# A change to a kernel

A Trainium2 kernel in Tile. Each change is traced through the code before it is run; then its result is given, and at the end why.

## The inputs

From the reference program:

~~~python
D_MODEL = 2048
BATCH = 1
SEQ = 128
DEPTH = 1
DEC_BATCH = 1
DEC_SEQ = 128
PAST_LEN = 128
GRID_W = 64
HEAD_DIM = 128
A_HEADS = 8
A_KV_HEADS = 2
A_GROUP = A_HEADS // A_KV_HEADS
A_WINDOW = 128
BLOCK = 128
B_HEADS = 8
NA_ROWS_MAX = 8
NA_COLS = 16
D_FF = 4 * D_MODEL
ROPE_THETA = 10000.0
EPS = 1e-6
NEG = -1e30
Q_BLOCK = 128
A_Q = A_HEADS * HEAD_DIM
A_KV = A_KV_HEADS * HEAD_DIM
B_QKV = B_HEADS * HEAD_DIM
SPLIT_POINTS = (A_Q, A_Q + A_KV, A_Q + 2 * A_KV, A_Q + 2 * A_KV + B_QKV,
                A_Q + 2 * A_KV + 2 * B_QKV, A_Q + 2 * A_KV + 3 * B_QKV,
                A_Q + 2 * A_KV + 3 * B_QKV + D_MODEL)
IN_WIDTH = A_Q + 2 * A_KV + 3 * B_QKV + 2 * D_MODEL
SCALE = HEAD_DIM ** -0.5
kernel_name = "hybrid_dit_window_gqa_natten_prefix_step"
_drawn_inputs = setup_inputs
def setup_inputs(seed: int = 0) -> dict:
    key = jax.random.key(seed)
    ks = jax.random.split(key, 24)
    f32 = jnp.float32
    def nrm(k, shape, scale):
        return jax.random.normal(k, shape, f32) * scale
    return {
        "x_prompt": nrm(ks[0], (BATCH, SEQ, D_MODEL), 1.0),
        "x_sample": nrm(ks[1], (DEC_BATCH, DEC_SEQ, D_MODEL), 1.0),
        "cache_a_k": nrm(ks[2], (DEC_BATCH, DEPTH, PAST_LEN, A_KV_HEADS, HEAD_DIM), 1.0),
        "cache_a_v": nrm(ks[3], (DEC_BATCH, DEPTH, PAST_LEN, A_KV_HEADS, HEAD_DIM), 1.0),
        "cache_b_k": nrm(ks[4], (DEC_BATCH, DEPTH, PAST_LEN, B_HEADS, HEAD_DIM), 1.0),
        "cache_b_v": nrm(ks[5], (DEC_BATCH, DEPTH, PAST_LEN, B_HEADS, HEAD_DIM), 1.0),
        "c": nrm(ks[6], (DEC_BATCH, D_MODEL), 1.0),
        "c_ctx": nrm(ks[7], (D_MODEL,), 1.0),
        "norm1_w": 1.0 + nrm(ks[8], (DEPTH, D_MODEL), 0.01),
        "norm2_w": 1.0 + nrm(ks[9], (DEPTH, D_MODEL), 0.01),
        "w_ada": nrm(ks[10], (DEPTH, D_MODEL, 6 * D_MODEL), D_MODEL ** -0.5),
        "b_ada": nrm(ks[11], (DEPTH, 6 * D_MODEL), 0.01),
        "w_in": nrm(ks[12], (DEPTH, D_MODEL, IN_WIDTH), D_MODEL ** -0.5),
        "q_norm_a": 1.0 + nrm(ks[13], (DEPTH, HEAD_DIM), 0.01),
        "k_norm_a": 1.0 + nrm(ks[14], (DEPTH, HEAD_DIM), 0.01),
        "q_norm_b": 1.0 + nrm(ks[15], (DEPTH, HEAD_DIM), 0.01),
        "k_norm_b": 1.0 + nrm(ks[16], (DEPTH, HEAD_DIM), 0.01),
        "sink_a": nrm(ks[17], (DEPTH, A_HEADS), 0.5),
        "rpb_b": nrm(ks[18], (DEPTH, B_HEADS, 2 * NA_ROWS_MAX - 1, 2 * NA_COLS - 1), 0.1),
        "w_br_a": nrm(ks[19], (DEPTH, A_Q, D_MODEL), A_Q ** -0.5),
        "w_br_b": nrm(ks[20], (DEPTH, B_QKV, D_MODEL), B_QKV ** -0.5),
        "w_out": nrm(ks[21], (DEPTH, D_MODEL, D_MODEL), D_MODEL ** -0.5),
        "w_up": nrm(ks[22], (DEPTH, D_MODEL, D_FF), D_MODEL ** -0.5),
        "w_down": nrm(ks[23], (DEPTH, D_FF, D_MODEL), D_FF ** -0.5),
    }
def setup_inputs(seed=0):
    import zlib
    import numpy as np
    out = dict(_drawn_inputs(seed))
    spreads = {}
    factors = {'cache_a_k': 2.736,
     'norm1_w': 6.395,
     'norm2_w': 32.191,
     'b_ada': 3.235,
     'q_norm_a': 8.0,
     'k_norm_a': 5.731,
     'q_norm_b': 8.0,
     'k_norm_b': 5.521,
     'sink_a': 8.0,
     'rpb_b': 8.0,
     'cache_a_v': 8.0,
     'cache_b_k': 8.0,
     'cache_b_v': 8.0}
    for name, (base, spread) in spreads.items():
        noise = np.random.default_rng([zlib.crc32(name.encode()), seed]).standard_normal(out[name].shape)
        drawn = base * np.exp(spread * noise) if base else spread * noise
        out[name] = __import__('jax').numpy.asarray(drawn.astype(out[name].dtype))
    for name, factor in factors.items():
        out[name] = (out[name] * factor).astype(out[name].dtype)
    return out
~~~

## The kernel

This version passes the check below. Parts that the changes do not touch are left out, as marked.

~~~python
from contextlib import ExitStack
import numpy as np
import concourse.bass as bass
import concourse.tile as tile
from concourse import mybir
from concourse._compat import with_exitstack
from concourse.masks import make_identity
F32 = mybir.dt.float32
F32R = mybir.dt.float32r
BF16 = mybir.dt.bfloat16
AF = mybir.ActivationFunctionType
OP = mybir.AluOpType
AX = mybir.AxisListType
P = 128
D = 2048
KC = D // P
HD = 128
NH = 8
GRID_W = 64
NA_COLS = 16
DFF = 8192
EPS = 1e-6
NEG = -1e30
SCALE = HD ** -0.5
GEN = 48
JOB_GAP = 5
JOB_AT = (0, 1, 3, 6, 8)
POST_AT = {("kvA", 0): -3, ("qA", 0): 0, ("qA", 1): 3, ("kB", 0): 6, ("qB", 0): 9, ("kB", 1): 13, ("qB", 1): 17}
LA = 4
T_AT = (4, 4)
PREP_IN = (4, 6)
LA_OUT = {3: 3, 4: 2, 5: 2, 6: 2, 7: 2, 8: 2}
RL = 4
SS_AT = (56,60,64,68,136,140,146,150)
FB_DVE = 8
DOT_RATE = ((44, 0.5), (52, 1.15), (72, 0.6), (88, 1.4), (112, 1.0), (120, 1.45), (152, 0.95), (168, 1.1))
DOT_G2 = 8, 3.2
PIECES = [[2 * i, 2 * i + 1] for i in range(8)]
CHUNKS = [2, 2, 2, 4, 6]
ADA_AT = [None, 3, 11, 18, 23, 29, 34, 39]
XS_AT = {1: 6, 2: 15, 3: 26}
COL = {"qA": 0, "kvA": 1024, "qB": 1536, "kB": 2560, "vB": 3584, "gA": 4608, "gB": 6656}
@with_exitstack
def tile_hybrid_step(ctx: ExitStack, tc: tile.TileContext, a):
    nc = tc.nc
    ctx.enter_context(tc.manual_schedule())
    cp = ctx.enter_context(tc.tile_pool(name="consts", bufs=1))
    gp = ctx.enter_context(tc.tile_pool(name="gen", bufs=GEN))
    sp = ctx.enter_context(tc.tile_pool(name="small", bufs=6))
    pacc = ctx.enter_context(tc.tile_pool(name="pacc", bufs=4, space=bass.MemoryType.PSUM))
    paux = ctx.enter_context(tc.tile_pool(name="paux", bufs=4, space=bass.MemoryType.PSUM))
    act, dve, pe, pool, sync = nc.scalar, nc.vector, nc.tensor, nc.gpsimd, nc.sync
    def G(name, dt=F32):
        return gp.tile([P, 1024], dt, name=name, tag="g")
    def SM(n, name):
        return sp.tile([P, 32], F32, name=name, tag="s", bufs=14)[:, :n]
    def bank(name, pool_=None):
        return (pool_ or paux).tile([P, 512], F32, name=name, tag="b")
    def copy(out, in_):
        act.activation(out, in_, AF.Copy)
    def split(hi, lo, full):
        copy(hi, full)
        dve.tensor_tensor(lo, full, hi.bitcast(F32), op=OP.subtract)
    cols = cp.tile([P, 164], F32, name="cols")
    act.dma_start(cols, a["cols"])
    xnT = [G(f"xnT{g}").rearrange("p (k s t) -> p k s t", k=4, s=2) for g in range(4)]
    for g in range(4):
# ... lines 68 to 72 left out
    dve.memset(wm, 0.0)
    ps_warm = bank("ps_warm", pacc)
    def warm(n):
        for _ in range(n):
            pe.matmul(ps_warm, wm[:, 0:P], wm, start=True, stop=True)
    onef = cp.tile([P, P], F32, name="onef")
    dve.memset(onef, 1.0)
    pw = cp.tile([P, 64], F32, name="pw")
    pool.memset(pw, -0.5)
    cpad = cp.tile([P, KC, 32], F32, name="cpad")
    pool.memset(cpad, 0.0)
    ident = cp.tile([P, P], F32, name="ident")
    make_identity(nc, ident)
    inv = cp.tile([P, 1], F32, name="inv")
    pool.memset(inv, 1.0 / (32 * D))
    first = SM(1, "first")
    act.activation(first, pw[:, 0:1], AF.Sigmoid)
    def rsqrt(out, in_, add):
        n = in_.shape[-1]
        t = SM(n, "rs")
        pool.tensor_scalar(t, in_, add, None, op0=OP.add)
        pool.tensor_tensor(out, t, pw[:, :n], op=OP.pow)
    warm(9)
    ps_ss = bank("ps_ss")
    def square_x(g):
        sq = G("sq")
        full = xnT[g].rearrange("p k s t -> p (k s t)")
        act.activation(sq[:, 0:512], full[:, 0:512], AF.Square)
        dve.tensor_tensor(sq[:, 512:1024], full[:, 512:1024], full[:, 512:1024], op=OP.mult)
        for k in range(4):
            pe.matmul(ps_ss[32 * k:32 * k + 32, 0:256], onef[:, 0:32], sq[:, 256 * k:256 * k + 256],
                      start=g == 0, stop=g == 3, tile_position=(0, 32 * k))
    square_x(0)
    sg = SM(32, "sg")
    act.activation(sg, cols[:, 0:32], AF.Sigmoid)
    dve.tensor_tensor(cpad[:, :, 0:2].rearrange("p k s -> p s k"),
                      cols[:, 0:32].rearrange("p (s k) -> p s k", s=2),
# ... lines 110 to 114 left out
    rt = cp.tile([P, 512], F32, name="rt")
    rD, rB = rt[:, 0:256].rearrange("p (s t) -> p s t", s=2), rt[:, 256:512]
    def stat_tok():
        ss = sp.tile([P, 512], F32, name="ss", tag="S", bufs=2)[:, 0:256]
        copy(ss, ps_ss[:, 0:256])
        for s in range(2):
            pe.matmul(ps_ss[:, 256 + s:257 + s], ss[:, s * P:s * P + P], inv, start=True, stop=True)
        dve.tensor_scalar(r, ps_ss[:, 256:258], EPS, None, op0=OP.add)
        pool.tensor_tensor(r, r, pw[:, 0:2], op=OP.pow)
        for s in range(2):
            dve.tensor_scalar(rD[:, s, :], ident, r[:, s:s + 1], None, op0=OP.mult)
    def stat_all():
        ps_r = bank("ps_r")[:, 0:256]
        pe.matmul(ps_r, onef, rD.rearrange("p s t -> p (s t)"), start=True, stop=True)
        copy(rB, ps_r)
    def x_scale(g, k0=0, k1=4):
        v = xnT[g][:, k0:k1].rearrange("p k s t -> p k (s t)")
        dve.tensor_tensor(v, v, rB.unsqueeze(1).to_broadcast([P, k1 - k0, 256]), op=OP.mult)
    def wsrc(w, k0, c0):
        return w[k0 // 2, c0 // 512]
    wsteps = []
    cal = {}
    def at(i, fn):
        cal.setdefault(i, []).append(fn)
    pre = {}
    loads = []
    def load_at(i, fn):
        loads.append((i, len(loads), fn))
    def add_step(src, mm, key, half=0):
        st = {"half": half, "mm": mm, "key": key, "i": len(wsteps)}
        wsteps.append(st)
        def load():
            st["raw"] = G("raw")
            sync.dma_start(st["raw"], src)
        load_at(st["i"] - LA, load)
    def add_w(w, k0, c0, mm, key):
        for half in range(2):
            add_step(wsrc(w, k0 + 2 * half, c0), mm, key, half)
    def prep_hi(st):
        st["hi"] = G("wH", F32R)
        copy(st["hi"], st["raw"])
    def prep_lo(st, k):
        if k == 0:
            st["lo"] = G("wL", F32R)
        c = slice(512 * k, 512 * k + 512)
        dve.tensor_tensor(st["lo"][:, c], st["raw"][:, c], st["hi"].bitcast(F32)[:, c], op=OP.subtract)
    def prep(st):
        if "hi" not in st:
            prep_hi(st)
        if "lo" not in st:
            st["lo"] = G("wL", F32R)
            dve.tensor_tensor(st["lo"], st["raw"], st["hi"].bitcast(F32), op=OP.subtract)
        st.pop("raw")
        st["hl"] = tuple(st.pop(n).rearrange("p (k n) -> p k n", k=2) for n in ("hi", "lo"))
    prep_next = [0]
    def prep_to(end):
        while prep_next[0] < min(len(wsteps), end):
            prep(wsteps[prep_next[0]])
            prep_next[0] += 1
    la_at = {}
    def run():
        loads.sort(key=lambda x: x[:2])
        for st in wsteps:
            while loads and loads[0][0] <= st["i"] + RL:
                loads.pop(0)[2]()
            for j in sorted(j for j in pre if j <= st["i"]):
                for fn in pre.pop(j):
                    fn()
            prep_to(st["i"] + la_at.get(st["i"], LA) + 1)
            st["mm"](st)
            st["hl"] = None
            for fn in cal.pop(st["i"], []):
                fn()
    def mm3(acc, stat, st, first, last, order=(0, 1)):
        wh, wl = st["hl"]
        for k in range(2):
            kk = 2 * st["half"] + k
            for tb in order:
                sh, sl = stat(kk, tb)
                f, l = first and k == 0, last and k == 1
                pe.matmul(acc[tb], sh, wh[:, k, :], start=f, stop=False)
                pe.matmul(acc[tb], sh, wl[:, k, :], start=False, stop=False)
                pe.matmul(acc[tb], sl, wh[:, k, :], start=False, stop=l)
    def pair_load(box, nsub, fb):
        for q in range(4):
            box[fb, q] = G("araw")
            sync.dma_start(box[fb, q], a["w_pair"][nsub, fb][:, 1024 * q:1024 * q + 1024])
    def pair_mm_q(box, j, fb, q):
        if j == 0 and q == 0:
            box["ps"] = bank("ps_ada")
        raw = box.pop((fb, q)).rearrange("p (k n) -> p k n", k=4)
        for k in range(4):
            pe.matmul(box["ps"][32 * k:32 * k + 32, 256 * j:256 * j + 256], cpad[:, 4 * q + k, :], raw[:, k, :],
                      start=j == 0 and q == 0, stop=j == 1 and q == 3, tile_position=(0, 32 * k))
    def pair_mm(box, j, fb):
        for q in range(4):
            pair_mm_q(box, j, fb, q)
    def ada_evac(box, n=512):
        box["S"] = sp.tile([P, 512], F32, name="S", tag="S", bufs=2)
        copy(box["S"][:, 0:n], box.pop("ps")[:, 0:n])
    mod = {}
    def ada_cols(box, nsub, k0, nk):
        shT, scT = mod[nsub]
        ps = bank("ps_sel")
        for i in range(2 * nk):
            pe.transpose(ps[:, i * P:(i + 1) * P], box["S"][:, i * P:(i + 1) * P], ident)
        ks = slice(k0, k0 + nk)
        t = SM(4 * nk, "t")
        dve.tensor_reduce(t.rearrange("p (i m) -> p i m", m=2),
                          ps[:, 0:2 * nk * P].rearrange("p (i j m) -> p i m j", j=4, m=32)[:, :, 0:2, :],
                          axis=AX.X, op=OP.add)
        tv = t.rearrange("p (k w s) -> p w k s", w=2, s=2)
        for w, dst in ((1, scT), (0, shT)):
            b = baT[:, 3 * nsub + w, ks].unsqueeze(2).to_broadcast([P, nk, 2])
            dve.tensor_tensor(dst[:, ks, :], tv[:, w], b, op=OP.add)
        dve.scalar_tensor_tensor(scT[:, ks, :], scT[:, ks, :], 1.0,
                                 nwT[:, nsub, ks].unsqueeze(2).to_broadcast([P, nk, 2]), op0=OP.add, op1=OP.mult)
    for n in range(2):
        mod[n] = (cp.tile([P, KC, 2], F32, name=f"shT{n}"), cp.tile([P, KC, 2], F32, name=f"scT{n}"))
    hH, hL = [None] * 4, [None] * 4
    def make_h(k0, nk):
        shT, scT = mod[0]
        g = k0 // 4
        if k0 % 4 == 0:
            hH[g], hL[g] = (G(f"h{x}{g}", F32R).rearrange("p (k s t) -> p k s t", k=4, s=2) for x in "HL")
        for kk in range(k0, k0 + nk):
            for s in range(2):
                v = xnT[g][:, kk % 4, s, :]
                if s:
                    dve.tensor_scalar(v, v, scT[:, kk, s:s + 1], shT[:, kk, s:s + 1], op0=OP.mult, op1=OP.add)
                else:
                    act.activation(v, v, AF.Identity, scale=scT[:, kk, s:s + 1], bias=shT[:, kk, s:s + 1])
    def split_h(k0, nk):
        g, ks = k0 // 4, slice(k0 % 4, k0 % 4 + nk)
        split(hH[g][:, ks], hL[g][:, ks], xnT[g][:, ks])
    def h_stat(g):
        return lambda kk, tb: (hH[g][:, kk, tb, :], hL[g][:, kk, tb, :])
    w_in = a["w_in"]
    first_units = [("qA", 0), ("qA", 1), ("kvA", 0), ("qB", 0), ("qB", 1), ("kB", 0), ("kB", 1), ("vB", 0), ("vB", 1)]
    late_units = []
    nf = len(first_units)
    units = {}
    def start_steps(u, k0, nk):
        box = {}
        def mm(st, kt):
            if kt == 0:
                box["acc"] = [bank("acc", pacc) for _ in range(2)]
            acc = box["acc"]
            wh, wl = st["hl"]
            last = kt + 2 == nk
            for k in range(2):
                g, kg = divmod(k0 + kt + k, 4)
                for tb in range(2):
                    sh, sl = hH[g][:, kg, tb, :], hL[g][:, kg, tb, :]
                    pe.matmul(acc[tb], sh, wh[:, k, :], start=kt == 0 and k == 0, stop=False)
                    pe.matmul(acc[tb], sh, wl[:, k, :], start=False, stop=False)
                    pe.matmul(acc[tb], sl, wh[:, k, :], start=False, stop=last and k == 1)
            if not last:
                return
            if k0 == 0:
                units[u] = G(f"u_{u[0]}{u[1]}").rearrange("p (s n) -> p s n", s=2)
            for tb in range(2):
                if k0 == 0:
                    copy(units[u][:, tb, :], acc[tb])
                else:
                    dve.tensor_tensor(units[u][:, tb, :], units[u][:, tb, :], acc[tb], op=OP.add)
            box.clear()
        for kt in range(0, nk, 2):
            add_step(wsrc(w_in, k0 + kt, COL[u[0]] + 512 * u[1]), lambda st, kt=kt: mm(st, kt), u)
    def pre_at(i, fn):
        pre.setdefault(i, []).append(fn)
    def mod_pair(f):
        box, k0 = {}, 2 * f
# ... lines 288 to 310 left out
        at(i, lambda g=g: x_scale(g))
    k0 = 0
    for nk in CHUNKS:
        for u in first_units:
            start_steps(u, k0, nk)
        k0 += nk
    def unit(w, c0, ktiles, stat, evac, key, order="both"):
        box = {}
        n = len(ktiles)
        for j, k0 in enumerate(ktiles):
            def mm(st, j=j):
                if j == 0 and st["half"] == 0:
                    box["acc"] = [bank("acc", pacc) for _ in range(2)]
                mm3(box["acc"], stat(j), st, j == 0 and st["half"] == 0, j == n - 1 and st["half"] == 1)
                if j == n - 1 and st["half"] == 1:
                    evac(box["acc"])
            add_w(w, k0, c0, mm, key)
    def unit_raw(u):
        def evac(acc):
            units[u] = G(f"u_{u[0]}{u[1]}").rearrange("p (s n) -> p s n", s=2)
            for tb in range(2):
                copy(units[u][:, tb, :], acc[tb])
        return evac
# ... lines 334 to 337 left out
    def unit_gate(u):
        def evac(acc):
            gates[u] = G(f"g_{u[0]}{u[1]}").rearrange("p (s n) -> p s n", s=2)
            for tb in range(2):
                act.activation(gates[u][:, tb, :], acc[tb], AF.Sigmoid if u in direct else AF.Copy)
        return evac
    direct = {("gA", 2), ("gA", 3)}
    for u in [("gB", n) for n in range(4)] + [("gA", n) for n in range(4)]:
        unit(w_in, COL[u[0]] + 512 * u[1], [0, 4, 8, 12], h_stat, unit_gate(u), u)
    def end_of(key):
        return max(st["i"] for st in wsteps if st["key"] == key)
    K2 = {}
    def load_consts():
        rc = G("rope")[:, 0:256].rearrange("p (a b c) -> p a b c", a=2, b=4)
        sync.dma_start(rc.rearrange("p a b c -> p (a b c)"), a["rope"])
        wb = cp.tile([P, 3, HD], F32, name="wb")
# ... lines 354 to 365 left out
        sk = cp.tile([P, 2, NH], F32, name="sink")
# ... lines 367 to 392 left out
    T = {}
    qk = {}
    def qk_stat(u, nh):
        raw = units[u]
        sq = G("sq").rearrange("p (s h d) -> p s h d", s=2, d=HD)[:, :, 0:nh, :]
        for s in range(2):
            act.activation(sq[:, s].rearrange("p h d -> p (h d)"), raw[:, s, 0:nh * HD], AF.Square)
        ssq, r = SM(2 * nh, "ssq"), SM(2 * nh, "rq")
        dve.tensor_reduce(ssq.rearrange("p (s h) -> p s h", s=2), sq, axis=AX.X, op=OP.add)
        rsqrt(r, ssq, HD * EPS)
        qk[u] = sq, r
    def qk_apply(u, nh):
        name, raw = u[0], units[u]
# ... lines 406 to 441 left out
    def v_out(u):
        pool.dma_start(a["new_b_v"][0, 0, :, 4 * u[1]:4 * u[1] + 4, :].rearrange("t h d -> t (h d)"), units[u][:, 0, :])
# ... lines 444 to 448 left out
        at(i, lambda u=u, nh=nh: qk_stat(u, nh))
# ... lines 450 to 455 left out
        st = {}
        nb = 1 + s
        nk = P * nb
        def kT(h, b):
            if mix == "A":
                return T["kvA", 0][:, s, g, :] if b == 0 else K2["kTcA"][:, g, :]
            return T["kB", g][:, s, h, :] if b == 0 else K2["kTcB"][:, 4 * g + h, :]
        def v(h, b):
            if mix == "A":
                return units["kvA", 0][:, s, 256 + g * P:256 + (g + 1) * P] if b == 0 else K2["ca"][:, 1, g, :]
            return units["vB", g][:, s, h * P:(h + 1) * P] if b == 0 else K2["cbv"][:, 4 * g + h, :]
        def scores():
            q = T["q" + mix, g]
            st["S"] = []
            for i in range(nb):
                st["S"].append(bank("ps_S"))
            hb = 4 // nb
            for h in range(4):
                for b in range(nb):
                    o = ((h % hb) * nb + b) * P
                    pe.matmul(st["S"][h // hb][:, o:o + P], q[:, s, h, :], kT(h, b), start=True, stop=True)
# ... lines 477 to 506 left out
        def normalise():
            den, prob = st["den"], st["P"]
            if mix == "A":
                dve.tensor_tensor(den, den, st["es"], op=OP.add)
            rd = SM(4, "rd")
            dve.reciprocal(rd, den)
            dve.tensor_tensor(prob[:, :, 0:nk], prob[:, :, 0:nk], rd.unsqueeze(2).to_broadcast([P, 4, nk]), op=OP.mult)
        def probs_T():
            st["PT"] = G("probT").rearrange("p (b h q) -> p b h q", b=2, h=4)
            for b in range(nb):
                ps = bank("ps_PT")
                for h in range(4):
                    pe.transpose(ps[:, h * P:(h + 1) * P], st["P"][:, h, b * P:(b + 1) * P], ident)
                copy(st["PT"][:, b].rearrange("p h q -> p (h q)"), ps)
# ... lines 521 to 543 left out
    def sigmoids():
        for u in gates:
            if u not in direct:
                t = gates[u].rearrange("p s n -> p (s n)")
                act.activation(t, t, AF.Sigmoid)
# ... lines 549 to 552 left out
    mt = {}
    def tT(src, hi, lo):
        for s in range(2):
            ps = bank("ps_T")
            for k in range(4):
                pe.transpose(ps[:, k * P:(k + 1) * P], src[:, s, k * P:(k + 1) * P], ident)
            psv = ps.rearrange("p (k t) -> p k t", k=4)
            copy(hi[:, :, s, :], psv)
            dve.tensor_tensor(lo[:, :, s, :], psv, hi[:, :, s, :].bitcast(F32), op=OP.subtract)
    def HL(name):
        return [G(name + x, F32R).rearrange("p (k s t) -> p k s t", k=4, s=2) for x in "HL"]
    def br_unit(n):
        def evac_a(acc):
            for s in range(2):
                dve.tensor_tensor(gates["gA", n][:, s, :], gates["gA", n][:, s, :], acc[s], op=OP.mult)
        def evac_b(acc):
            gb = gates.pop(("gB", n))
            ga = gates.pop(("gA", n))
            for s in range(2):
                dve.tensor_tensor(gb[:, s, :], gb[:, s, :], acc[s], op=OP.mult)
                dve.tensor_tensor(ga[:, s, :], ga[:, s, :], gb[:, s, :], op=OP.add)
            mt[n] = ga
        def stat(mix):
            return lambda j: (lambda kk, tb: (oH[mix, j][:, kk, tb, :], oL[mix, j][:, kk, tb, :]))
        unit(a["w_br_a"], 512 * n, [0, 4], stat("A"), evac_a, ("ya", n))
        unit(a["w_br_b"], 512 * n, [0, 4], stat("B"), evac_b, ("yb", n))
        def trans():
            mH[n], mL[n] = HL(f"m{n}")
            tT(mt.pop(n), mH[n], mL[n])
# ... lines 582 to 588 left out
    def load_x(n):
        x1[n] = G(f"x1_{n}").rearrange("p (s n) -> p s n", s=2)
        for s in range(2):
            sync.dma_start(x1[n][:, s, :], xin[s][:, n * 512:(n + 1) * 512])
    ssq2 = cp.tile([P, 2, 4], F32, name="ssq2")
    def resid(which, acc, n, s):
        t = sp.tile([P, 512], F32, name="t", tag="S", bufs=2)
        dve.tensor_tensor(t, gbc[which, n][:, s, :], acc, op=OP.mult)
        dve.tensor_tensor(x1[n][:, s, :], x1[n][:, s, :], t, op=OP.add)
    def square_sum(n, s):
        t = sp.tile([P, 512], F32, name="t", tag="S", bufs=2)
        act.activation(t, x1[n][:, s, :], AF.Square, accum_out=ssq2[:, s, n:n + 1])
    def m_stat(j):
        return lambda kk, tb: (mH[j][:, kk, tb, :], mL[j][:, kk, tb, :])
# ... lines 603 to 605 left out
    def out_unit(n):
        def evac(acc):
            for s in range(2):
                resid("g1", acc[s], n, s)
                square_sum(n, s)
        unit(a["w_out"], 512 * n, [0, 4, 8, 12], m_stat, evac, ("out", n))
    def split_unit(w, c0, stat, evac_s, key, mid):
        box = {"hl": []}
        tiles = [{} for _ in range(4)]
        def pass_s(s, at_k):
            for j in range(8):
                st = box["hl"][j]
                for k in range(2):
                    kk = 2 * (j % 2) + k
                    sh, sl = stat(j // 2)(kk, s)
                    pe.matmul(box["acc"][s], sh, st[0][:, k, :], start=j == 0 and k == 0, stop=False)
                    pe.matmul(box["acc"][s], sh, st[1][:, k, :], start=False, stop=False)
                    pe.matmul(box["acc"][s], sl, st[0][:, k, :], start=False, stop=j == 7 and k == 1)
                for fn in at_k.get(j, []):
                    fn()
            evac_s(box["acc"][s], s)
        for j in range(4):
            def mm(st, j=j):
                jj = 2 * j + st["half"]
                if jj == 0:
                    box["acc"] = [bank("acc", pacc) for _ in range(2)]
                box["hl"].append(st["hl"])
                stt = st["hl"]
                for k in range(2):
                    kk = 2 * st["half"] + k
                    sh, sl = stat(j)(kk, 0)
                    pe.matmul(box["acc"][0], sh, stt[0][:, k, :], start=jj == 0 and k == 0, stop=False)
                    pe.matmul(box["acc"][0], sh, stt[1][:, k, :], start=False, stop=False)
                    pe.matmul(box["acc"][0], sl, stt[0][:, k, :], start=False, stop=jj == 7 and k == 1)
                for fn in mid.get((0, jj), []):
                    fn()
                if jj == 7:
                    evac_s(box["acc"][0], 0)
                    pass_s(1, {i: mid.get((1, i), []) for i in range(8)})
                    box.clear()
            add_w(w, 4 * j, c0, mm, key)
    for n in range(3):
        out_unit(n)
    h2f, h2H, h2L = {}, {}, {}
    def norm2(s):
        sst, ms, r = SM(1, "ss"), SM(1, "ms"), SM(1, "r")
        dve.tensor_reduce(sst, ssq2[:, s, :], axis=AX.X, op=OP.add)
        dve.tensor_scalar(ms, sst, 1.0 / D, None, op0=OP.mult)
        rsqrt(r, ms, EPS)
        prep_to(end_of(("out", 3)) + 1 + PREP_IN[s])
        for n in range(4):
            if n not in h2f:
                h2f[n] = G(f"h2f{n}").rearrange("p (s n) -> p s n", s=2)
            if n % 2:
                act.activation(h2f[n][:, s, :], x1[n][:, s, :], AF.Copy, scale=r)
            else:
                dve.tensor_scalar(h2f[n][:, s, :], x1[n][:, s, :], r, None, op0=OP.mult)
    def norm2_T(s, g):
        shT, scT = mod[1]
        if g not in h2H:
            h2H[g], h2L[g] = HL(f"h2{g}")
        ps = bank("ps_h2")
        for k in range(4):
            pe.transpose(ps[:, k * P:(k + 1) * P], h2f[g][:, s, k * P:(k + 1) * P], ident)
        full = h2f[g][:, s, :].rearrange("p (k t) -> p k t", k=4)
        for k in range(4):
            kk = 4 * g + k
            if g % 2:
                dve.tensor_scalar(full[:, k, :], ps[:, k * P:(k + 1) * P], scT[:, kk, s:s + 1], shT[:, kk, s:s + 1],
                                  op0=OP.mult, op1=OP.add)
            else:
                act.activation(full[:, k, :], ps[:, k * P:(k + 1) * P], AF.Identity,
                               scale=scT[:, kk, s:s + 1], bias=shT[:, kk, s:s + 1])
    def norm2_split(s, g):
        split(h2H[g][:, :, s, :], h2L[g][:, :, s, :], h2f[g][:, s, :].rearrange("p (k t) -> p k t", k=4))
    def norm2_at(p, s):
        T, S = (lambda g: lambda: norm2_T(s, g)), (lambda g: lambda: norm2_split(s, g))
        j = T_AT[s]
        return {(p, j): [T(0), T(1), S(0)], (p, j + 1): [T(2), T(3), S(1)], (p, j + 2): [S(2), S(3)]}
    def evac_out3(acc, s):
        resid("g1", acc, 3, s)
        square_sum(3, s)
        norm2(s)
    split_unit(a["w_out"], 512 * 3, m_stat, evac_out3, ("out", 3), norm2_at(1, 0))
    aH, aL = {}, {}
    up_r = {}
    def h2_stat(j):
        return lambda kk, tb: (h2H[j][:, kk, tb, :], h2L[j][:, kk, tb, :])
    def up_evac(n, acc, s):
        if n not in up_r:
            up_r[n] = G(f"up{n}").rearrange("p (s n) -> p s n", s=2)
        act.activation(up_r[n][:, s, :], acc, AF.Relu)
        act.activation(up_r[n][:, s, :], up_r[n][:, s, :], AF.Square)
    def up_T(n):
        aH[n], aL[n] = HL(f"a{n}")
        tT(up_r.pop(n), aH[n], aL[n])
    def up_unit(n):
        w, c0 = a["w_up"], 512 * n
        if n == 0:
            split_unit(w, c0, h2_stat, lambda acc, s: up_evac(0, acc, s), ("up", 0), norm2_at(0, 1))
        else:
            unit(w, c0, [0, 4, 8, 12], h2_stat,
                 lambda acc: [up_evac(n, acc[s], s) for s in range(2)], ("up", n))
        at(end_of(("up", n)) + 2, lambda: up_T(n))
    def last_unit(w, c0, ktiles, stat, evac_s, key):
        box = {"hl": {}}
        n = 2 * len(ktiles)
        def mms(q, tb):
            wh, wl = box["hl"][q]
            for k in range(2):
                sh, sl = stat(q // 2)(2 * (q % 2) + k, tb)
                pe.matmul(box["acc"][tb], sh, wh[:, k, :], start=q == 0 and k == 0, stop=False)
                pe.matmul(box["acc"][tb], sh, wl[:, k, :], start=False, stop=False)
                pe.matmul(box["acc"][tb], sl, wh[:, k, :], start=False, stop=q == n - 1 and k == 1)
        for j, k0 in enumerate(ktiles):
            def mm(st, j=j):
                q = 2 * j + st["half"]
                if q == 0:
                    box["acc"] = [bank("acc", pacc) for _ in range(2)]
                box["hl"][q] = st["hl"]
                mms(q, 0)
                if q < n - 2:
                    mms(q, 1)
                if q == n - 1:
                    evac_s(box["acc"], 0)
                    mms(q - 1, 1)
                    mms(q, 1)
                    evac_s(box["acc"], 1)
                    box.clear()
            add_w(w, k0, c0, mm, key)
    dsum = {}
    last = len(PIECES) - 1
    def gate_sum(n):
        d = dsum.pop(n)
        for s in range(2):
            dve.tensor_tensor(d[:, s, :], d[:, s, :], gbc["g2", n][:, s, :], op=OP.mult)
            dve.tensor_tensor(x1[n][:, s, :], x1[n][:, s, :], d[:, s, :], op=OP.add)
    def out_s(acc, n, s):
        resid("g2", acc[s], n, s)
        out = a["y_prompt"] if s == 0 else a["y_sample"]
        sync.dma_start(out[0][:, n * 512:(n + 1) * 512], x1[n][:, s, :])
    def down_unit(p, n):
        def evac(acc):
            if p == 0:
                dsum[n] = G(f"dsum{n}").rearrange("p (s n) -> p s n", s=2)
            for s in range(2):
                if p == last:
                    out_s(acc, n, s)
                elif p == 0:
                    copy(dsum[n][:, s, :], acc[s])
                else:
                    dve.tensor_tensor(dsum[n][:, s, :], dsum[n][:, s, :], acc[s], op=OP.add)
        def stat(j):
            return lambda kk, tb: (aH[PIECES[p][j]][:, kk, tb, :], aL[PIECES[p][j]][:, kk, tb, :])
        if p == last and n == 3:
            last_unit(a["w_down"], 512 * n, [4 * j for j in PIECES[p]], stat, lambda acc, s: out_s(acc, n, s), ("down", p, n))
            return
        unit(a["w_down"], 512 * n, [4 * j for j in PIECES[p]], stat, evac, ("down", p, n))
        if p == last - 1:
            at(end_of(("down", p, n)) + 3, lambda: gate_sum(n))
    for n in PIECES[0]:
        up_unit(n)
    for p in range(len(PIECES)):
        nxt = PIECES[p + 1] if p + 1 < len(PIECES) else []
        for n in nxt[:1]:
            up_unit(n)
        for n in range(4):
            down_unit(p, n)
        for n in nxt[1:]:
            up_unit(n)
    def ex(i, fn):
        extra.setdefault(i, []).append(fn)
    extra = {}
    dp = ctx.enter_context(tc.tile_pool(name="dram", bufs=1, space=bass.MemoryType.DRAM))
    gcol = {n: cp.tile([P, 2, KC], F32, name=f"gc_{n}") for n in ("g1", "g2")}
    cB = {}
    def load_cond(h, tag):
        for s in range(2):
            cB[s, h, tag] = G(f"cB{s}")
            sync.dma_start(cB[s, h, tag], a["crow"][s:s + 1, 1024 * h:1024 * h + 1024].partition_broadcast(P))
    def silu_cond(s, h, tag):
        t, c = G("sgB"), cB[s, h, tag]
        act.activation(t, c, AF.Sigmoid)
        dve.tensor_tensor(c, c, t, op=OP.mult)
    def dot_load(box, job, h):
        which, fb = job
        box["raw"] = G("aT")
        src = a["w_gT"][which == "g2", fb, h] if which in gcol else a["w_adaT"][which, fb - FB_DVE, h]
        sync.dma_start(box["raw"], src)
    def dot(box, job, h, s, tag):
        which, fb = job
        if which in gcol:
            dst, part = gcol[which][:, s, fb:fb + 1], 2 + 3 * (which == "g2")
        else:
            dst, part = mod[1][which][:, fb, s:s + 1], 3 + which
        out = box["raw"] if s else sp.tile([P, 1024], BF16, name="junk", tag="S", bufs=2)
        dve.tensor_tensor_reduce(out, box["raw"], cB[s, h, tag], 1.0, dst if h else baT[:, part, fb:fb + 1],
                                 OP.mult, OP.add, dst)
    def dot_end():
        scT = mod[1][1][:, FB_DVE:KC, :]
        nw = nwT[:, 1, FB_DVE:KC].unsqueeze(2).to_broadcast([P, KC - FB_DVE, 2])
        dve.scalar_tensor_tensor(scT, scT, 1.0, nw, op0=OP.add, op1=OP.mult)
    grow = {}
    def gate_rows(which):
        ps = bank("ps_gr")
        pe.transpose(ps[0:2 * KC, 0:P], gcol[which].rearrange("p s k -> p (s k)"), ident)
        row = sp.tile([P, 512], F32, name="grow", tag="S", bufs=2)[0:2 * KC, 0:P]
        copy(row, ps[0:2 * KC, 0:P])
        grow[which] = dp.tile([2 * KC, P], F32, name=f"gr_{which}")
        sync.dma_start(grow[which], row)
    def gate_bc(which, n):
        gbc[which, n] = G(f"{which}_{n}").rearrange("p (s n) -> p s n", s=2)
        rows = grow[which].rearrange("(s k) f -> s (k f)", s=2)
        for s in range(2):
            sync.dma_start(gbc[which, n][:, s, :], rows[s:s + 1, 512 * n:512 * n + 512].partition_broadcast(P))
    def place(jobs, i0, rate, end):
        out, credit, i = [], 0.0, i0
        for job in jobs:
            while credit < 2.45:
                credit += [r for j, r in rate if j <= i][-1]
                i += 1
            credit -= 2.45
            out.append((i, job))
        assert i < end, (i, end)
        return out
    def dots(jobs, tag):
        for h in range(2):
            i0 = min(i for i, (job, hh) in jobs if hh == h)
            load_at(i0 - 5, lambda h=h: load_cond(h, tag))
            for s in range(2):
                ex(i0 - 3 + s, lambda s=s, h=h: silu_cond(s, h, tag))
        for i, (job, h) in jobs:
            box = {}
            load_at(i - 2, lambda box=box, job=job, h=h: dot_load(box, job, h))
            for s in range(2):
                ex(i + s, lambda box=box, job=job, h=h, s=s: dot(box, job, h, s, tag))
    g1 = [("g1", fb) for fb in range(KC)]
    ss = [(w, fb) for fb in range(FB_DVE, KC) for w in range(2)]
    placed = place([(j, 0) for j in g1 + ss] + [(j, 1) for j in g1 + ss], DOT_RATE[0][0], DOT_RATE, end_of(("out", 2)))
    dots(placed, "a")
    ex(placed[-1][0] + 2, dot_end)
    i = 2 + max(i for i, (job, h) in placed if job[0] == "g1")
    assert i + 6 < end_of(("out", 0)), i
    ex(i, lambda: gate_rows("g1"))
    for n in range(4):
        load_at(max(i + 6, end_of(("out", n)) - 6), lambda n=n: gate_bc("g1", n))
    for c in range(FB_DVE // 2):
        box = {}
        for j in range(2):
            i = SS_AT[2 * c + j]
            load_at(i, lambda box=box, c=c, j=j: pair_load(box, 1, 2 * c + j))
            ex(i, lambda box=box, c=c, j=j: pair_mm(box, j, 2 * c + j))
        ex(i, lambda box=box: ada_evac(box))
        ex(i + 1, lambda box=box, c=c: ada_cols(box, 1, 2 * c, 2))
    assert i + 1 <= end_of(("out", 2)), (i, end_of(("out", 2)))
    i0 = end_of(("up", 2)) + DOT_G2[0]
    g2 = [(i0 + int(DOT_G2[1] * n), (("g2", n % KC), n // KC)) for n in range(2 * KC)]
    dots(g2, "b")
    i = g2[-1][0] + 2
    ex(i, lambda: gate_rows("g2"))
    for n in range(4):
        e = end_of(("down", last - 1, n))
        assert i + 6 < e
        load_at(e - 6, lambda n=n: gate_bc("g2", n))
    e = end_of(("out", 3))
    for i in range(88, 120):
        la_at[i] = 3
    for i, v in LA_OUT.items():
        la_at[e + i] = v
    for i, fns in extra.items():
        cal[i] = fns + cal.get(i, [])
    run()
    assert not cal and not pre, (sorted(cal), sorted(pre))
_INS = ["x_prompt", "x_sample", "cache_a_k", "cache_a_v", "cache_b_k", "cache_b_v", "c", "c_ctx", "norm1_w", "norm2_w",
        "w_ada", "b_ada", "w_in", "q_norm_a", "k_norm_a", "q_norm_b", "k_norm_b", "sink_a", "rpb_b", "w_br_a", "w_br_b",
        "w_out", "w_up", "w_down"]
_OUTS = [("y_prompt", (1, 128, 2048)), ("y_sample", (1, 128, 2048)), ("new_a_k", (1, 1, 128, 2, 128)),
         ("new_a_v", (1, 1, 128, 2, 128)), ("new_b_k", (1, 1, 128, 8, 128)), ("new_b_v", (1, 1, 128, 8, 128))]
def _rope_table():
    n = HD // 4
    pos = np.arange(128)
    inv = np.float32(10000.0) ** (-np.arange(n, dtype=np.float32) / np.float32(n))
    out = np.zeros((128, 2, 4, n), np.float32)
    for i, p in enumerate((pos // GRID_W, pos % GRID_W)):
        ang = p.astype(np.float32)[:, None] * inv
        out[:, 0, 2 * i] = out[:, 0, 2 * i + 1] = np.cos(ang)
        out[:, 1, 2 * i], out[:, 1, 2 * i + 1] = -np.sin(ang), np.sin(ang)
    return out.reshape(128, 2 * HD)
def _layout(x):
    def tiles(w, n=512):
        k, m = w.shape
        return w.reshape(k // 256, 2, P, m // n, n).transpose(0, 3, 2, 1, 4).reshape(k // 256, m // n, P, 2 * n)
    out = {n: x[n] for n in ("x_prompt", "x_sample", "b_ada", "q_norm_a", "k_norm_a", "q_norm_b", "k_norm_b", "sink_a",
                             "cache_a_v", "cache_b_v")}
    for n in ("w_in", "w_br_a", "w_br_b", "w_out", "w_up", "w_down"):
        out[n] = tiles(x[n][0])
    out["xT"] = np.stack([x["x_prompt"][0], x["x_sample"][0]]).reshape(2, P, 4, 4, P).transpose(2, 4, 3, 0, 1).reshape(4, P, 1024)
    rows = np.concatenate([x["c_ctx"], x["c"][0], x["b_ada"][0], x["norm1_w"][0], x["norm2_w"][0]]
                          + [x[n][0] for n in ("q_norm_a", "k_norm_a", "q_norm_b", "k_norm_b")])
    out["cols"] = rows.reshape(164, P).T
    ada = x["w_ada"][0]
    pairs = []
    for p in (0, 3):
        w = ada[:, p * D:(p + 2) * D].reshape(KC, P, 2, KC, P)
        pairs.append(w.transpose(3, 1, 0, 2, 4).reshape(KC, P, KC * 2 * P))
    out["w_pair"] = np.stack(pairs)
    def rows_of(part, f0):
        w = ada[:, part * D + f0 * P:(part + 1) * D]
        return w.reshape(2, 1024, KC - f0, P).transpose(2, 0, 3, 1)
    out["w_adaT"] = np.stack([rows_of(p, FB_DVE) for p in (3, 4)])
    out["w_gT"] = np.stack([rows_of(p, 0) for p in (2, 5)])
    out["crow"] = np.stack([x["c_ctx"], x["c"][0]])
    out["cache_a_kT"] = x["cache_a_k"][0, 0].transpose(2, 1, 0)
    out["cache_b_kT"] = x["cache_b_k"][0, 0].transpose(2, 1, 0)
    q, k = np.arange(P)[:, None], np.arange(P)[None, :]
    rpb = x["rpb_b"][0]
    dr = k // GRID_W - q // GRID_W + rpb.shape[1] // 2
    dc = np.clip(k % GRID_W - q % GRID_W + rpb.shape[2] // 2, 0, rpb.shape[2] - 1)
    out["rpb_qk"] = rpb[:, dr, dc].transpose(1, 0, 2).reshape(P, NH * P)
    return {n: np.ascontiguousarray(v) for n, v in out.items()}
def kernel(**inputs):
    import concourse.bacc as bacc
    from concourse.bass_utils import run_bass_kernel_spmd
    nc = bacc.Bacc("TRN2", target_bir_lowering=False, num_devices=1)
    arrays, aps = {}, {}
    given = _layout({n: np.asarray(inputs[n]) for n in _INS})
    given["rope"] = _rope_table()
    for n, v in given.items():
        arrays[f"in_{n}"] = v
        aps[n] = nc.dram_tensor(f"in_{n}", v.shape, mybir.dt.from_np(v.dtype), kind="ExternalInput").ap()
    for n, shape in _OUTS:
        aps[n] = nc.dram_tensor(f"out_{n}", shape, F32, kind="ExternalOutput").ap()
    with tile.TileContext(nc) as tc:
        tile_hybrid_step(tc, aps)
    r = run_bass_kernel_spmd(nc, [arrays], core_ids=[0])
    return tuple(r.results[0][f"out_{n}"] for n, _ in _OUTS)
~~~

## The check

Each version is built for the chip and then run in the instruction-level simulator with its race detector on. The run must end, and the outputs must be finite and agree with the reference within bounds. A version can fail by a data race, a semaphore race, a deadlock, NaN or inf, wrong values, a read of memory that it has not written, or a refusal by the build. The simulator fills memory that was never written with NaN and refuses most reads of bytes that still belong to an earlier tile. Tile gives a tile its slot at its first write; tiles of one tag take their slots in the order in which the code first writes them, while other ready work may be reordered; a deadlock over slots is found when the kernel is built.

## Change 1, to the kernel above

~~~diff
--- before.py
+++ after.py
@@ -36,6 +36,8 @@
 DOT_RATE = ((44, 0.5), (52, 1.15), (72, 0.6), (88, 1.4), (112, 1.0), (120, 1.45), (152, 0.95), (168, 1.1))
 DOT_G2 = 8, 3.2
 PIECES = [[2 * i, 2 * i + 1] for i in range(8)]
+FAST = {p: (0, 2, 4, 6, 7) for p in range(1, 8)}
+NFAST, T_PAIR = 5, (10, 12)
 CHUNKS = [2, 2, 2, 4, 6]
 ADA_AT = [None, 3, 11, 18, 23, 29, 34, 39]
 XS_AT = {1: 6, 2: 15, 3: 26}
@@ -159,6 +161,9 @@
         c = slice(512 * k, 512 * k + 512)
         dve.tensor_tensor(st["lo"][:, c], st["raw"][:, c], st["hi"].bitcast(F32)[:, c], op=OP.subtract)
     def prep(st):
+        if "prep" in st:
+            st.pop("prep")()
+            return
         if "hi" not in st:
             prep_hi(st)
         if "lo" not in st:
@@ -183,6 +188,7 @@
             prep_to(st["i"] + la_at.get(st["i"], LA) + 1)
             st["mm"](st)
             st["hl"] = None
+            st["mm"] = None
             for fn in cal.pop(st["i"], []):
                 fn()
     def mm3(acc, stat, st, first, last, order=(0, 1)):
@@ -733,6 +739,117 @@
                     evac_s(box["acc"], 1)
                     box.clear()
             add_w(w, k0, c0, mm, key)
+    sH, sL = {}, {}
+    def fast_stat(g):
+        h = h2f[g].rearrange("p s (q k t) -> p s q k t", q=2, k=2)
+        a11, a12, a21, a22 = (h[:, s, :, k, :] for s in range(2) for k in range(2))
+        full = G("sfull")
+        t = full.rearrange("p (c q t) -> p c q t", c=4, q=2)
+        sH[g], sL[g] = (G(f"s{x}{g}", F32R) for x in "HL")
+        dve.tensor_tensor(t[:, 0], a21, a22, op=OP.subtract)
+        dve.tensor_tensor(t[:, 1], t[:, 0], a11, op=OP.subtract)
+        dve.tensor_tensor(t[:, 2], a11, a21, op=OP.subtract)
+        dve.tensor_tensor(t[:, 3], a12, t[:, 1], op=OP.add)
+        split(sH[g], sL[g], full)
+        sH[g], sL[g] = (x.rearrange("p (c q t) -> p c q t", c=4, q=2) for x in (sH[g], sL[g]))
+    def up_pair(p):
+        n0, n1 = PIECES[p]
+        w, box, key = a["w_up"], {}, ("up", n0)
+        fast = FAST[p]
+        def mm(name, stat, hi, lo, l, finish=()):
+            acc, f = box[name], name not in box["begun"]
+            box["begun"].add(name)
+            pe.matmul(acc, stat[0], hi, start=f, stop=False)
+            pe.matmul(acc, stat[0], lo, start=False, stop=False)
+            pe.matmul(acc, stat[1], hi, start=False, stop=l)
+        def x(j, k, s):
+            g, kk = j // 2, 2 * (j % 2) + k
+            return h2H[g][:, kk, s, :], h2L[g][:, kk, s, :]
+        def sc(j, c):
+            return sH[j // 2][:, c, j % 2, :], sL[j // 2][:, c, j % 2, :]
+        def open_banks():
+            box["begun"] = set()
+            for name in ("Q1", "Q2", "Q6", "Q7"):
+                box[name] = bank(name, pacc)
+            for name in ("Q3", "Q4", "Q5") + (("Z",) if len(fast) < 8 else ()):
+                box[name] = bank(name)
+        order = sorted(range(8), key=lambda i: i)
+        kinds = [i in fast for i in order]
+        assert kinds[0] and kinds[-1]
+        jf = iter(range(NFAST))
+        js = iter(range(NFAST, 8))
+        nf = 0
+        for pos, is_fast in enumerate(kinds):
+            end = pos == 7
+            if not is_fast:
+                j = next(js)
+                for i, (n, names) in enumerate(((n0, ("Q2", "Q4")), (n1, ("Q3", "Z")))):
+                    lastz = not any(not k for k in kinds[pos + 1:])
+                    def plain(st, j=j, names=names, lastz=lastz):
+                        wh, wl = st["hl"]
+                        for k in range(2):
+                            for s in range(2):
+                                mm(names[s], x(j, k, s), wh[:, k, :], wl[:, k, :], names[s] == "Z" and lastz and k == 1)
+                    add_step(wsrc(w, 2 * j, 512 * n), plain, key)
+                continue
+            j = next(jf)
+            b = {}
+            def prep_x(b=b):
+                b["XH"] = G("XH", F32R)
+                copy(b["XH"], b["x"]["raw"])
+            def prep_y(b=b):
+                X, Y = b["x"].pop("raw"), b["y"].pop("raw")
+                b["YB"], b["XL"] = G("YB", F32R), G("XL", F32R)
+                b["tH"], b["tL"], b["uH"], b["uL"] = (G(n, F32R) for n in ("tH", "tL", "uH", "uL"))
+                t = G("t13")
+                copy(b["YB"][:, 0:512], Y[:, 512:1024])
+                dve.tensor_tensor(t.rearrange("p (a n) -> p a n", a=2), X.rearrange("p (a n) -> p a n", a=2),
+                                  Y[:, 0:512].unsqueeze(1).to_broadcast([P, 2, 512]), op=OP.add)
+                copy(b["tH"], t)
+                dve.tensor_tensor(Y[:, 0:512], t[:, 0:512], X[:, 512:1024], op=OP.add)
+                dve.tensor_tensor(b["YB"][:, 512:1024], Y[:, 512:1024], b["YB"][:, 0:512].bitcast(F32), op=OP.subtract)
+                dve.tensor_tensor(Y[:, 512:1024], Y[:, 0:512], Y[:, 512:1024], op=OP.add)
+                copy(b["uH"], Y)
+                dve.tensor_tensor(b["XL"], X, b["XH"].bitcast(F32), op=OP.subtract)
+                dve.tensor_tensor(b["tL"], t, b["tH"].bitcast(F32), op=OP.subtract)
+                dve.tensor_tensor(b["uL"], Y, b["uH"].bitcast(F32), op=OP.subtract)
+            def mm_x(st, b=b, j=j, pos=pos, end=end):
+                if pos == 0:
+                    open_banks()
+                mm("Q1", x(j, 0, 0), b["XH"][:, 0:512], b["XL"][:, 0:512], end)
+                if not end:
+                    mm("Q3", sc(j, 3), b["XH"][:, 512:1024], b["XL"][:, 512:1024], False)
+            def mm_y(st, b=b, j=j, end=end):
+                u0, u1 = (G(f"up{n}").rearrange("p (s n) -> p s n", s=2) for n in (n0, n1)) if end else (None, None)
+                if end:
+                    copy(u0[:, 0, :], box["Q1"])
+                lo, hi = slice(0, 512), slice(512, 1024)
+                todo = [("Q6", sc(j, 1), b["uH"][:, lo], b["uL"][:, lo]), ("Q2", x(j, 1, 0), b["YB"][:, lo], b["YB"][:, hi]),
+                        ("Q7", sc(j, 2), b["tH"][:, hi], b["tL"][:, hi]), ("Q4", x(j, 1, 1), b["uH"][:, hi], b["uL"][:, hi]),
+                        ("Q5", sc(j, 0), b["tH"][:, lo], b["tL"][:, lo])]
+                if end:
+                    todo.append(("Q3", sc(j, 3), b["XH"][:, hi], b["XL"][:, hi]))
+                add, sub = OP.add, OP.subtract
+                post = {"Q6": [(u1[:, 0, :], u0[:, 0, :], "Q6", add)], "Q2": [(u0[:, 0, :], u0[:, 0, :], "Q2", add)],
+                        "Q7": [(u1[:, 1, :], u1[:, 0, :], "Q7", add)], "Q4": [(u0[:, 1, :], u1[:, 1, :], "Q4", add)],
+                        "Q5": [(u1[:, 0, :], "Q5", u1[:, 0, :], sub), (u1[:, 1, :], "Q5", u1[:, 1, :], sub)]
+                        + ([(u1[:, 1, :], u1[:, 1, :], "Z", add)] if "Z" in box else []),
+                        "Q3": [(u1[:, 0, :], u1[:, 0, :], "Q3", add)]} if end else {}
+                for name, stat, h, l in todo:
+                    mm(name, stat, h, l, end)
+                    for out, i0, i1, op in post.get(name, []):
+                        dve.tensor_tensor(out, *(box[v] if isinstance(v, str) else v for v in (i0, i1)), op=op)
+                b.clear()
+                if end:
+                    for n, u in ((n0, u0), (n1, u1)):
+                        up_r[n] = u
+                        for f in (AF.Relu, AF.Square):
+                            act.activation(u.rearrange("p s n -> p (s n)"), u.rearrange("p s n -> p (s n)"), f)
+                    box.clear()
+            for i, (nm, pf, mf) in enumerate((("x", prep_x, mm_x), ("y", prep_y, mm_y))):
+                add_step(a["w_upF"][p - 1, j, i], mf, key)
+                b[nm] = wsteps[-1]
+                wsteps[-1]["prep"] = pf
     dsum = {}
     last = len(PIECES) - 1
     def gate_sum(n):
@@ -765,14 +882,15 @@
             at(end_of(("down", p, n)) + 3, lambda: gate_sum(n))
     for n in PIECES[0]:
         up_unit(n)
+    for g in range((NFAST + 1) // 2):
+        at(end_of(("up", 0)) + 1 + g, lambda g=g: fast_stat(g))
     for p in range(len(PIECES)):
-        nxt = PIECES[p + 1] if p + 1 < len(PIECES) else []
-        for n in nxt[:1]:
-            up_unit(n)
+        if p < last:
+            up_pair(p + 1)
+            for n, i in zip(PIECES[p + 1], T_PAIR):
+                at(len(wsteps) + i, lambda n=n: up_T(n))
         for n in range(4):
             down_unit(p, n)
-        for n in nxt[1:]:
-            up_unit(n)
     def ex(i, fn):
         extra.setdefault(i, []).append(fn)
     extra = {}
@@ -858,7 +976,7 @@
         ex(i, lambda box=box: ada_evac(box))
         ex(i + 1, lambda box=box, c=c: ada_cols(box, 1, 2 * c, 2))
     assert i + 1 <= end_of(("out", 2)), (i, end_of(("out", 2)))
-    i0 = end_of(("up", 2)) + DOT_G2[0]
+    i0 = end_of(("up", 1)) + DOT_G2[0]
     g2 = [(i0 + int(DOT_G2[1] * n), (("g2", n % KC), n // KC)) for n in range(2 * KC)]
     dots(g2, "b")
     i = g2[-1][0] + 2
@@ -899,6 +1017,10 @@
                              "cache_a_v", "cache_b_v")}
     for n in ("w_in", "w_br_a", "w_br_b", "w_out", "w_up", "w_down"):
         out[n] = tiles(x[n][0])
+    wu = x["w_up"][0].reshape(8, 2, P, 8, 2, 512)
+    wu = wu[:NFAST, :, :, 1:]
+    f = [np.concatenate([wu[:, 0, :, :, 0], wu[:, 1, :, :, 1]], -1), np.concatenate([wu[:, 0, :, :, 1], wu[:, 1, :, :, 0]], -1)]
+    out["w_upF"] = np.stack(f, 0).transpose(3, 1, 0, 2, 4)
     out["xT"] = np.stack([x["x_prompt"][0], x["x_sample"][0]]).reshape(2, P, 4, 4, P).transpose(2, 4, 3, 0, 1).reshape(4, P, 1024)
     rows = np.concatenate([x["c_ctx"], x["c"][0], x["b_ada"][0], x["norm1_w"][0], x["norm2_w"][0]]
                           + [x[n][0] for n in ("q_norm_a", "k_norm_a", "q_norm_b", "k_norm_b")])
~~~

### Trace

1. The diff, in order.
 - Constants `FAST`, `NFAST=5`, `T_PAIR=(10,12)` are added.
 - `prep` gains a branch that calls a custom function. `run` clears `st["mm"]`.
 - `fast_stat` builds `sH/sL` (tag "g") from `h2f`.
 - `up_pair` uses seven or eight PSUM banks (`Q1,Q2,Q6,Q7` in pacc; `Q3,Q4,Q5,Z` in paux), reads `w_upF`, and fills `up_r`.
 - The p loop calls `up_pair(p+1)`, places `up_T`, then runs the downs.
 - `i0` of the g2 dots moves to `end_of(("up", 1)) + 8`.
 - `_layout` adds `w_upF`.

2. Layout. `wu` is (8,2,P,8,2,512), cut to (5,2,P,7,2,512). f[0] = [B11 | B22] and f[1] = [B12 | B21], each (5,P,7,1024). Stacked and transposed by (3,1,0,2,4), they give (7,5,2,P,1024). `a["w_upF"][p - 1, j, i]` is [P,1024], with p-1 in 0..6 and j in 0..4, in bounds.

3. Is the algebra right? The stationary sums are c0 = a21-a22, c1 = a21-a22-a11, c2 = a11-a21, c3 = a12+c1. In `prep_y`, t = [B11+B12 | B22+B12] and Y[0:512] = B11+B12+B22. YB takes the high and low parts of B21 before Y's upper half is overwritten, and that half becomes B11+B12+B22+B21 (op add).
 - C11 = Q1+Q2 holds.
 - Q1+Q6+Q7 = a21B11 - a22(B11+B12+B22); adding Q4 = a22(sum+B21) leaves a21B11+a22B21, which is C21.
 - Q5-(Q1+Q6)+Q3 = a11B12+a12B22, which is C12.
 - Q5-(Q1+Q6+Q7) = a21B12+a22B22, which is C22.
 The plain steps add to Q2, Q4, Q3 and Z, each reaching one output block only. Values are right.

4. Flags and operands. kinds = T F T F T F T T: five fast, three plain, with j=5,6,7 for the plain ones. Each name starts once through `begun` and has its own bank, so the Trainium skill's PSUM rule about one group clearing another's bits is kept. At pos 5 `lastz` is True. Every post instruction has at most one PSUM input; `"Q5"` is paired with `u1`, in SBUF. All writes to PSUM are TensorE's, with full fp32 output.

5. Who writes `h2f` before `fast_stat`? Let E be the last step of up 1. Up 0 ends at E-8, and its `norm2_at(0, 1)` calls land at up 0's steps 4, 5 and 6. `fast_stat(0..2)` run at E-7, E-6 and E-5; the first fast matmul is at E+1. j=4 uses g=2, q=0, which is made. Closed by those indices.

6. Prep of a fast pair: `b["x"]` and `b["y"]` are set when the steps are added. `prep_x` reads raw X, `prep_y` pops both, and the raws are loaded up to eight steps earlier. Every half of XH, XL, YB, tH, tL, uH and uL is written before its matmul.

7. Where do the pairs lie? A pair has 5·2 + 3·2 = 16 steps and a down piece 4·2·2 = 16. Pair 1 is E+1..E+16, down 0 E+17..E+32, pair 2 E+33..E+48, pair 3 E+65..E+80, pair 4 E+97..E+112. These are relative to E, so left-out lines before it do not matter.

8. Banks in a pair. pacc has 4 slots of tag "b" and all are held by Q1, Q2, Q6, Q7. paux has 4: Q3 is first written at offset 0, Q4 and Q5 at offset 1, Z at offset 3 (the n1 step of pos 1). Their last reads are the DVE post instructions at offset 15. So from offset 3 to 15 paux has no free slot. Does any callback take a paux bank in that span?

9. `up_T(1)` is registered by `up_unit(1)` at E+2, offset 1 of pair 1. Q3, Q4 and Q5 hold three slots; Z has not been written. The two `ps_T` tiles pass through the fourth slot in turn and Z gets it at offset 3. This is narrow, yet it closes. The later `up_T` calls run at `len(wsteps) + 10` and `+ 12`, inside a down piece of 16 steps, with all pair banks already read.

10. `gate_rows("g2")` also calls `bank("ps_gr")`, which is paux. i0 = E+8. The last job, n=31, is at i0 + int(99.2) = E+107. `i = g2[-1][0] + 2` = E+109. Pair 4 begins at E+97, so this is offset 12: the callback runs after pos 6's `mm_x`, with pos 6's `mm_y` and pos 7 still to come. `end_of(("up", 1))` stays the old single unit, since pair keys are even n0. The figure stands.

11. Follow it. The transpose into `ps_gr` needs a paux slot. Q3, Q4, Q5 and Z are all held: Q4 and Q5 are written again at offsets 13 and 15, Q3 at offset 15, and Z is read by the post of Q5 at offset 15. Those matmuls stand behind the transpose on TensorE, and the kernel enters `tc.manual_schedule()`, whose name indicates code order. The Trainium skill states that matmuls start and complete in program order, only weight loads being pulled ahead. So the transpose waits for a bank that is released after matmuls queued behind it: a cycle over slots. The dots themselves use tags "g" and "S" and take no bank.

12. The "g" pool, 48 slots. At pair 2 offset 11, code order holds roughly x1 4, h2 8, s 6, a 4, dsum 4, cB 2, dot raws 3, raws 6, prepared 10, plus five being made, about 52. Does this hang too? The waiting writes are on ScalarE and VectorE, while the matmuls of step 11 that free tiles are on TensorE and already have their operands. If engines advance separately this closes; if slots are given in one global order it would be a second stall of the same kind.

13. Weighing. Algebra, layout, flags and first writes hold. The bank demand of `gate_rows("g2")` inside pair 4 asks for a fifth paux slot with all four held, and PE order makes it a cycle. The doubt left is whether the builder could move that transpose past the pair. The forecast is a deadlock over slots, found at build.

Verdict before the run: it deadlocks (chance of passing: 21 in 100).

### Result

The version deadlocked.

~~~text
DeadlockException: Deadlock detected!
Tile ps_gr_8969 (needed by I-8970, InstMatmult from kernel.py::929) is waiting for a slot of tag 'b' of pool 'paux' (bufs=4); all of that tag's slots are held by Q3_8690, Q4_8691, Q5_8692, Z_8693.
If the tiles on a line above must be live at the same time, raise bufs= for their tag or give some of them another tag.
  line 1060, in kernel: with tile.TileContext(nc) as tc:
~~~

## Trying a fix

Steps 8, 10 and 11 found this. `ps_gr_8969` is the bank that `gate_rows("g2")` requests at E+109; `Q3_8690`, `Q4_8691`, `Q5_8692` and `Z_8693` are pair 4's sums, filling `bufs=4`. The callback must wait for pair 4's last step, E+112.

~~~diff
--- before.py
+++ after.py
@@ -980,5 +980,5 @@
     g2 = [(i0 + int(DOT_G2[1] * n), (("g2", n % KC), n // KC)) for n in range(2 * KC)]
     dots(g2, "b")
-    i = g2[-1][0] + 2
+    i = max(g2[-1][0] + 2, end_of(("up", PIECES[4][0])) + 2)
     ex(i, lambda: gate_rows("g2"))
     for n in range(4):
~~~

`gate_rows("g2")` moves to E+114, after the reads that free `Q3`, `Q4`, `Q5` and `Z` and before `up_T` at E+123. The assertion holds, as E+120 is below E+212, the end of the first down unit of piece 6. No tile is added. The remaining risk is a fault hidden behind pair 4, such as the 48 slots of tag "g"; pairs 2 and 3, which carried the dots too, are already past, so passing is likely. Chance of passing: 86 in 100.

The patched version passed the check.

The run confirms the move to E+114: pairs 1 to 7 run and their values pass, though not on a chip. The patch cures the fault, keeping every pair and giving up only the earlier place of `gate_rows("g2")`. "Must wait" is too strong: `DOT_G2` could be set so that the dots end before E+97. The literal 4 in `PIECES[4][0]` needs mending if the dots move into a later pair.

## Why change 1 failed

The deciding rule comes from the message: a tile waits until a slot of its tag is free. TensorE's code order, kept by `tc.manual_schedule()`, closes the cycle, because the matmuls that finish the open sums stand behind the transpose.

Before the change `up_unit` accumulated in two `pacc` banks, so `paux` held no long-lived sums of an up unit, and `gate_rows("g2")` could fall at any step of one.

On a chip. The build stops while the instructions are being ordered, so no program exists and nothing reaches a chip.

The trace in hindsight. Steps 8, 10 and 11 decided it, and the offsets in them hold when recounted. Step 11 rested partly on a guess, that the name `tc.manual_schedule()` "indicates code order"; the message settles that the builder did not move the transpose past the pair. Step 12's "about 52" tiles of tag "g" against 48 was an estimate, and the stall that it feared did not come: the patched version runs all seven pairs with `GEN = 48`. That run also bears out the layout, algebra and flags of steps 2 to 4, and the narrow passage of `up_T(1)` in step 9.

To carry over. When a change keeps PSUM accumulators open across many steps, count the slots of their pool at every step in that span, and place each callback scheduled by step number, such as `gate_rows`, against it, looking for one that takes a bank from the same pool.
